# A change to a kernel

A Trainium2 kernel in Tile. Each change is traced through the code before it is run; then its result is given, and at the end why.

## The inputs

From the reference program:

~~~python
D_MODEL = 1024
BATCH = 1
SEQ = 512
DEPTH = 1
HEAD_DIM = 64
N_Q_HEADS = 8
N_KV_HEADS = 2
GQA_GROUP = N_Q_HEADS // N_KV_HEADS
D_ATTN = N_Q_HEADS * HEAD_DIM
D_KV = N_KV_HEADS * HEAD_DIM
N_CONV_GROUPS = 8
D_CONV = D_MODEL - D_ATTN
D_MIX = D_ATTN + D_CONV
D_IN = D_ATTN + 2 * D_KV + 3 * D_CONV
WINDOW = 128
BLOCK = 128
CONV_WIDTH = 3
D_FF = 2816
ROPE_THETA = 10000.0
EPS = 1e-6
N_MOD = 6
DEPTH_2 = 2
N_MIXERS = 2
CHUNK = 64
RMS_EPS = 1e-6
RWKV_HEAD = 64
RWKV_HEADS = D_MODEL // RWKV_HEAD
DECAY_LORA = max(32, int(round(1.8 * D_MODEL ** 0.5 / 32)) * 32)
A_LORA = max(32, int(round(1.8 * D_MODEL ** 0.5 / 32)) * 32)
GATE_LORA = max(32, int(round(0.6 * D_MODEL ** 0.8 / 32)) * 32)
GN_EPS = 64e-5
N_SHIFT_MIX = 6
SGU_BLOCK = 128
D_SGU = D_MODEL
SGU_GROUPS = 8
SGU_GROUP_DIM = D_SGU // SGU_GROUPS
LN_EPS = 1e-5
D_FF_2 = -(-8 * D_MODEL // (3 * 256)) * 256
N_A = (DEPTH_2 + 1) // N_MIXERS + (0 if N_MIXERS == 2 else 0)
N_B = DEPTH_2 // N_MIXERS
def setup_inputs(seed=0):
    out = dict(first_inputs(seed))
    for name, value in second_inputs(seed + 1).items():
        if name != "x":
            out[name + "_2"] = value
    return out
def setup_inputs(seed=0):
    import zlib
    import numpy as np
    out = dict(_drawn_inputs(seed))
    spreads = {}
    factors = {'attn_sinks': 3.502, 'ffn_conv_b': 6.948, 'sgu_b_in_2': 4.075, 'sgu_ln_b_2': 7.987}
    for name, (base, spread) in spreads.items():
        noise = np.random.default_rng([zlib.crc32(name.encode()), seed]).standard_normal(out[name].shape)
        drawn = base * np.exp(spread * noise) if base else spread * noise
        out[name] = __import__('jax').numpy.asarray(drawn.astype(out[name].dtype))
    for name, factor in factors.items():
        out[name] = (out[name] * factor).astype(out[name].dtype)
    return out
~~~

## The kernel

This version passes the check below. Parts that the changes do not touch are left out, as marked.

~~~python
import math
from contextlib import ExitStack
import numpy as np
import concourse.bass as bass
import concourse.tile as tile
from concourse import mybir
F32 = mybir.dt.float32
F32R = mybir.dt.float32r
I32 = mybir.dt.int32
AF = mybir.ActivationFunctionType
ALU = mybir.AluOpType
AX = mybir.AxisListType
P = 128
T = 512
NB = 4
D = 1024
KD = 8
FF = 2816
# ... lines 19 to 29 left out
C_ID = 0
# ... lines 31 to 68 left out
def build(ctx, tc, I, out):
    nc = tc.nc
    V, S, G, TE = nc.vector, nc.scalar, nc.gpsimd, nc.tensor
    cst = ctx.enter_context(tc.tile_pool(name="cst", bufs=1))
    padp = ctx.enter_context(tc.tile_pool(name="padp", bufs=8))
    sml = ctx.enter_context(tc.tile_pool(name="sml", bufs=6))
    pmm = ctx.enter_context(tc.tile_pool(name="pmm", bufs=4, space=bass.MemoryType.PSUM))
# ... lines 76 to 78 left out
    def open_region(name, nbig, raw=4, hl=5):
        x = ExitStack()
        reg["x"] = x
        reg["big"] = x.enter_context(tc.tile_pool(name=f"big{name}", bufs=nbig, reuse_waits="tile"))
        reg["wp"] = x.enter_context(tc.tile_pool(name=f"wp{name}", bufs=hl, reuse_waits="tile"))
# ... lines 84 to 86 left out
    def T2(name, dt=F32, shape=None):
        return reg["big"].tile(shape or [P, T], dt, tag="t", name=name)
    def PM(name, shape=None):
        return pmm.tile(shape or [P, T], F32, tag="mm", name=name)
    def PS(name, shape=None):
        return psm.tile(shape or [P, T], F32, tag="sm", name=name)
    def PQ(name, shape=None):
        return pqm.tile(shape or [P, T], F32, tag="pq", name=name)
    def small(name, n, bufs=None):
        return sml.tile([P, n], F32, tag=f"s{n}", name=name)
    colsf = cst.tile([P, NCOL], F32, name="cols")
    nc.sync.dma_start(out=colsf, in_=I["cols"])
    con = cst.tile([P, C_END], F32, name="con")
    nc.scalar.dma_start(out=con, in_=I["consts"])
    ident = con[:, C_ID : C_ID + P]
    posi = T2("posi", I32)
    nc.scalar.dma_start(out=posi, in_=I["positions"].to_broadcast([P, T]))
    ones = cst.tile([P, P], F32, name="ones")
# ... lines 105 to 115 stand in the diff
        o = COL[name] + i
        return colsf[:, o : o + 1]
    def split(src, name):
        hi = T2(name + "h", F32R)
        lo = T2(name + "l", F32R)
        S.copy(hi, src)
        V.tensor_tensor(out=lo, in0=src, in1=hi, op=ALU.subtract)
        return hi, lo
    def wchunk(W, k0, nk, c0, ncol, name, rows=P):
        raw = reg["wp"].tile([P, nk, ncol], F32, tag="raw", name=name + "r", bufs=reg["raw"])
        w = max(ncol, P)
        hi = reg["wp"].tile([P, nk, w], F32R, tag="hi", name=name + "h")
        lo = reg["wp"].tile([P, nk, w], F32R, tag="lo", name=name + "l")
        if rows == P:
            src = W[k0 * P : (k0 + nk) * P, c0 : c0 + ncol].rearrange("(k p) c -> p k c", p=P)
            nc.sync.dma_start(out=raw, in_=src)
        else:
            nc.sync.dma_start(out=raw[:rows, 0, :], in_=W[k0 : k0 + rows, c0 : c0 + ncol])
        if w > ncol:
            G.memset(hi[:, :, ncol:].bitcast(F32), 0.0)
            G.memset(lo[:, :, ncol:].bitcast(F32), 0.0)
        S.copy(hi[:rows, :, :ncol], raw[:rows])
        V.tensor_tensor(out=lo[:rows, :, :ncol], in0=raw[:rows], in1=hi[:rows, :, :ncol], op=ALU.subtract)
        return hi, lo
    def dense(hs, W, c0, name, ncol=256, k0=0, swap=False):
        nk = len(hs)
        nm = max(1, ncol // P)
        if swap:
            pss = [PM(f"{name}p{m}", [P, 2, 256]) for m in range(2)]
        else:
            pss = [PM(f"{name}p{m}") for m in range(nm)]
        if swap:
            ws = [wchunk(W, k0 + kc, 4, c0, ncol, f"{name}w{kc}") for kc in range(0, nk, 4)]
            for b in range(NB):
                o = pss[b // 2][:, b % 2, :]
                bs = slice(b * P, (b + 1) * P)
                for k in range(nk):
                    hh, hl = hs[k]
                    wh, wl = ws[k // 4]
# ... lines 155 to 158 left out
        for kc in range(0, nk, 4):
            n = min(4, nk - kc)
            wh, wl = wchunk(W, k0 + kc, n, c0, ncol, f"{name}w{kc}")
            for m in range(nm):
                ms = slice(m * P, (m + 1) * P)
                for k in range(n):
                    hh, hl = hs[kc + k]
                    first, last = kc + k == 0, kc + k == nk - 1
# ... lines 167 to 170 left out
    HALF = (slice(0, 256), slice(256, 512))
    def dense_multi(specs, post, name, halves=False, pre=None):
        pss = [[PM(f"{name}{i}p{m}") for m in range(2)] for i in range(len(specs))]
        ws = {}
        nk = len(specs[0][0])
        def block(i, kc, sl):
            hs, W, c0, k0 = specs[i]
            n = min(4, nk - kc)
            if (i, kc) not in ws:
                ws[i, kc] = wchunk(W, (k0 + kc) % (W.shape[0] // P), n, c0, 256, f"{name}w{i}{kc}")
            wh, wl = ws[i, kc]
            for m in range(2):
                ms = slice(m * P, (m + 1) * P)
                o = pss[i][m][:, sl]
                for k in range(n):
                    hh, hl = hs[kc + k]
                    TE.matmul(o, wl[:, k, ms], hh[:, sl], start=kc + k == 0, stop=False)
                    TE.matmul(o, wh[:, k, ms], hl[:, sl], start=False, stop=False)
                    TE.matmul(o, wh[:, k, ms], hh[:, sl], start=False, stop=kc + k == nk - 1)
                if kc + n == nk:
                    post(i, m, pss[i][m], sl)
        if halves:
            for sl in HALF:
                for i in range(len(specs)):
                    for kc in range(0, nk, 4):
                        block(i, kc, sl)
        else:
            for kc in range(0, nk, 4):
                if pre:
# ... lines 200 to 254 stand in the diff
    modT = cst.tile([P, 48], F32, name="modT")
    ada = I["ada_w"]
    def ada_chunk(g, nv=5, merge=True):
        ps = PQ(f"psada{g}", [P, 2])
        raws = []
        for kk in range(4):
            raw = reg["big"].tile([P, 2, 256], F32, tag="ada", name=f"ada{g}_{kk}", bufs=10)
            nc.sync.dma_start(out=raw, in_=ada[kk * 256 : (kk + 1) * 256, g * 256 : (g + 1) * 256].rearrange("(k p) c -> p k c", p=P))
            raws.append(raw)
        va = reg["big"].tile([P, 256], F32, tag="adav", name=f"adav{g}", bufs=2)
        vb = reg["big"].tile([P, 256], F32, tag="adab", name=f"adab{g}", bufs=2)
        for k in range(KD):
            src, ck = raws[k // 2][:, k % 2, :], cact[:, k : k + 1]
            on_v = (k + 1) * nv // KD > k * nv // KD
            if on_v and k == (KD - 1) // nv:
                V.tensor_scalar(out=va, in0=src, scalar1=ck, scalar2=None, op0=ALU.mult)
            elif on_v:
                V.scalar_tensor_tensor(out=va, in0=src, scalar=ck, in1=va, op0=ALU.mult, op1=ALU.add)
            elif k == 0:
                S.activation(out=vb, in_=src, func=AF.Copy, scale=ck)
            else:
                vc = reg["big"].tile([P, 256], F32, tag="adac", name=f"adac{g}{k}", bufs=2)
                S.activation(out=vc, in_=src, func=AF.Copy, scale=ck)
                G.tensor_tensor(out=vb, in0=vb, in1=vc, op=ALU.add)
        if merge:
            V.tensor_tensor(out=va, in0=va, in1=vb, op=ALU.add)
        for q in range(2):
            TE.matmul(ps[:, q : q + 1], va[:, q * P : (q + 1) * P], ones[:, 0:1], start=True, stop=merge)
            if not merge:
                TE.matmul(ps[:, q : q + 1], vb[:, q * P : (q + 1) * P], ones[:, 0:1], start=False, stop=True)
        V.tensor_tensor(out=modT[:, g * 2 : (g + 1) * 2], in0=ps, in1=colsf[:, COL["ada_b"] + 2 * g : COL["ada_b"] + 2 * g + 2], op=ALU.add)
    SH1, SC1, G1, SH2, SC2, G2 = range(6)
    def mod(i, k):
# ... lines 288 to 306 stand in the diff
        ada_chunk(q, 4, False)
        qs = slice(2 * q, 2 * q + 2)
# ... lines 309 to 315 stand in the diff
    G.tensor_tensor(out=ang, in0=ang, in1=con[:, C_INV : C_INV + 1].to_broadcast([P, T]), op=ALU.mult)
    V.tensor_scalar(out=n_, in0=ang, scalar1=1.0 / TWO_PI, scalar2=con[:, C_INV + 2 : C_INV + 3], op0=ALU.mult, op1=ALU.add)
    V.tensor_scalar(out=n_, in0=n_, scalar1=MAGIC, scalar2=-MAGIC, op0=ALU.add, op1=ALU.add)
    src = ang
    for cw in (CW1, CW2, CW3, CW4):
        S.activation(out=u_, in_=n_, func=AF.Copy, scale=cw)
        G.tensor_tensor(out=t_, in0=src, in1=u_, op=ALU.subtract)
        src = t_
    V.tensor_scalar(out=t_, in0=t_, scalar1=con[:, C_INV + 3 : C_INV + 4], scalar2=3.1415925, op0=ALU.add, op1=ALU.min)
    V.tensor_scalar(out=t_, in0=t_, scalar1=-3.1415925, scalar2=None, op0=ALU.max)
    S.activation(out=n_, in_=t_, func=AF.Sin, scale=con[:, C_INV + 1 : C_INV + 2])
# ... lines 327 to 330 left out
    w_in = I["w_in"]
    def rope(ps, bias, name, scale=None):
        xq = T2(name + "x")
        S.activation(out=xq, in_=ps, func=AF.Identity, bias=bias)
# ... lines 335 to 338 left out
        V.tensor_tensor(out=xq, in0=xq, in1=ctab, op=ALU.mult)
        G.tensor_tensor(out=rt, in0=rt, in1=stab, op=ALU.mult)
        V.tensor_tensor(out=xq, in0=xq, in1=rt, op=ALU.add)
# ... lines 342 to 358 left out
        t_ = T2(f"kd{g}")
# ... lines 360 to 362 left out
    ps = PS("vtp", [P, NB, P])
# ... lines 364 to 370 left out
    V.tensor_scalar(out=nsink, in0=sinkb, scalar1=-1.0, scalar2=None, op0=ALU.mult)
    amask = con[:, C_MAT : C_MAT + 256]
    ssa = cst.tile([P, 2, NB], F32, name="ssa")
    yat = [T2(f"yat{n}", shape=[P, 8, 64]) for n in range(NB)]
    def attn_scores(n, g):
        nk = 256 if n else 128
# ... lines 377 to 390 left out
        V.scalar_tensor_tensor(out=nm, in0=mx, scalar=-1.0, in1=nsink[:, 4 * g : 4 * g + 4], op0=ALU.mult, op1=ALU.min)
        es = small(f"es{n}{g}", 4)
        V.tensor_tensor(out=es, in0=sk, in1=nm, op=ALU.add)
# ... lines 394 to 398 left out
        S.activation(out=es, in_=es, func=AF.Exp)
        V.tensor_tensor(out=den, in0=den, in1=es, op=ALU.add)
# ... lines 401 to 416 left out
        V.tensor_tensor(out=y, in0=yp, in1=den.unsqueeze(2).to_broadcast([P, 4, 64]), op=ALU.mult)
        jk = T2("jk", shape=[P, 4, 64])
        S.activation(out=jk, in_=y, func=AF.Square, accum_out=ssa[:, g, n : n + 1])
# ... lines 420 to 428 left out
    def pad_tile(name, npad):
        t_ = padp.tile([P, 516], F32, tag="pad", name=name)
        if npad:
            G.memset(t_[:, 0:npad], 0.0)
        return t_
# ... lines 434 to 441 left out
    for cg in range(2):
        attn_step()
        pss = dense(hs, w_in, 768 + cg * 256, f"gb{cg}")
# ... lines 445 to 450 left out
        pss = dense(hs, w_in, 1792 + cg * 256, f"xs{cg}")
        cv = []
        for m in range(2):
# ... lines 454 to 459 left out
            V.scalar_tensor_tensor(out=t_, in0=pt[:, 0:T], scalar=col("conv_w", j), in1=t_, op0=ALU.mult, op1=ALU.add)
            cv.append(t_)
        attn_step()
        pss = dense(hs, w_in, 1280 + cg * 256, f"gc{cg}")
        for m in range(2):
            j = 2 * cg + m
            V.scalar_tensor_tensor(out=cv[m], in0=pss[m], scalar=col("b_in", 10 + j), in1=cv[m], op0=ALU.add, op1=ALU.mult)
            mmacc(cacc, cv[m], j == 0)
            ycv.append(cv[m])
        for g in range(2):
            ada_chunk(8 + 2 * cg + g)
    attn_step()
    attn_step()
    ysp = [None] * 8
    def mix_norm(kc):
        if kc == 0:
            R = bcast(rstd(cacc, 512, 1e-6, "rc"), "Rc")
            for k in range(4):
# ... lines 478 to 513 stand in the diff
            fs = []
            for f in range(f0, f1, 2):
                gt = []
                def ev(i, m, ps, sl):
                    if sl.stop < T:
                        return
                    if i == 0:
                        gt.append(act(ps, f + m))
                    else:
                        V.tensor_tensor(out=gt[m], in0=ps, in1=gt[m], op=ALU.mult)
                        fs.append(split(gt[m], f"{name}f{f + m}"))
                if f == 0:
                    dense_multi([(hs, Wg, go, 0), (hs, Wu, uo, 0)], ev, f"{name}a", halves=True)
                else:
                    dense_multi([(hs, Wg, go + f * P, 0)], ev, f"{name}g{f}")
# ... lines 529 to 539 stand in the diff
        t_ = T2(f"gt{f}")
        V.tensor_scalar(out=t_, in0=gp[:, 2 : 2 + T], scalar1=col("ffn_conv_w", 44 + f), scalar2=col("ffn_conv_b", f), op0=ALU.mult, op1=ALU.add)
        V.scalar_tensor_tensor(out=t_, in0=gp[:, 1 : 1 + T], scalar=col("ffn_conv_w", 22 + f), in1=t_, op0=ALU.mult, op1=ALU.add)
        V.scalar_tensor_tensor(out=t_, in0=gp[:, 0:T], scalar=col("ffn_conv_w", f), in1=t_, op0=ALU.mult, op1=ALU.add)
        S.activation(out=t_, in_=t_, func=AF.Silu)
        return t_
    def act_silu(ps, f):
# ... lines 547 to 590 stand in the diff
    ydr = nc.dram_tensor("yspill", (KD, P, T), F32).ap()
    gdr = nc.dram_tensor("gspill", (2, P, T), F32).ap()
    BS = 32
    NBK = P // BS
    NP_ = 16 * NBK
    dgt = nc.dram_tensor("dg", (4, NBK, 16, BS, BS), F32).ap()
    dtt = nc.dram_tensor("dt", (4, 2, NBK, 16, BS, BS), F32).ap()
    wr = I["rwkv_w_rkv_2"]
    nka = cst.tile([P, 8], F32, name="nka")
    V.tensor_scalar(out=nka, in0=colsf[:, COL["rwkv_k_a_2"] : COL["rwkv_k_a_2"] + 8], scalar1=-1.0, scalar2=1.0, op0=ALU.mult, op1=ALU.add)
    rks = cst.tile([P, 8, 2], F32, name="rks")
    for a in range(2):
        V.tensor_scalar(out=rks[:, :, a], in0=colsf[:, COL["rwkv_r_k_2"] : COL["rwkv_r_k_2"] + 8], scalar1=con[:, C_SEL + a : C_SEL + a + 1], scalar2=None, op0=ALU.mult)
    mnegs = cst.tile([P, 64], F32, name="mnegs")
    bons = cst.tile([P, 64], F32, name="bons")
    facs = cst.tile([P, 32], F32, name="facs")
# ... lines 607 to 609 left out
    rwa = rwx.enter_context(tc.tile_pool(name="rwa", bufs=1))
    inx = ExitStack()
    mxp = inx.enter_context(tc.tile_pool(name="mxp", bufs=1))
    reg["wp"] = inx.enter_context(tc.tile_pool(name="wpb", bufs=2))
    reg["raw"] = 3
    def R2(pool, tag, name, bufs=1, dt=F32, shape=None):
        return pool.tile(shape or [P, T], dt, tag=tag, name=name, bufs=bufs)
    def split_to(src, hi, lo, eng):
        S.copy(hi, src)
        eng.tensor_tensor(out=lo, in0=src, in1=hi, op=ALU.subtract)
# ... lines 620 to 622 left out
        t_ = R2(mxp, "xx", f"xx{k}", 8)
        G.tensor_tensor(out=t_, in0=hp_[k][:, 0:T], in1=hp_[k][:, 1 : 1 + T], op=ALU.subtract)
# ... lines 625 to 632 left out
    def kr_group(m_, w, g, dst, name):
        pss = dense(m_, w, g * 256, f"{name}{g}")
# ... lines 635 to 641 left out
    def prep(j, pool, sfx):
# ... lines 643 to 663 left out
        S.activation(out=sg[:, :, 1:], in_=v4(pw), func=AF.Sigmoid, bias=col("rwkv_w0_2", j))
        at = R2(rwa, "at", f"at{j}")
        pa = lora(1, ma, f"pa{j}")
        S.activation(out=at, in_=pa, func=AF.Sigmoid, bias=col("rwkv_a0_2", j))
        kk = R2(rwa, "kk", f"kk{j}")
        V.tensor_scalar(out=kk, in0=kj, scalar1=col("rwkv_k_k_2", j), scalar2=None, op0=ALU.mult)
        sq = R2(rwa, "sq", f"sq{j}")
        S.activation(out=sq, in_=kk, func=AF.Square)
# ... lines 672 to 675 left out
        V.tensor_tensor(out=dd, in0=sg, in1=sg[:, :, 64:65].to_broadcast([P, NB, 129]), op=ALU.subtract)
        e1 = pad5(f"e1{j}")
        e2 = pad5(f"e2{j}")
        S.activation(out=e1, in_=dd, func=AF.Exp, scale=-RE)
        S.activation(out=e2, in_=dd, func=AF.Exp, scale=RE)
        k2 = R2(rwa, "k2", f"k2{j}")
        V.tensor_scalar(out=k2, in0=at, scalar1=col("rwkv_k_a_2", j), scalar2=nka[:, j : j + 1], op0=ALU.mult, op1=ALU.add)
        V.tensor_tensor(out=k2, in0=k2, in1=kj, op=ALU.mult)
        V.tensor_tensor(out=at, in0=kk, in1=at, op=ALU.mult)
        rk = R2(rwa, "rk", f"rk{j}")
        V.tensor_tensor(out=rk, in0=rj, in1=k2, op=ALU.mult)
        ps = PQ(f"psn{j}", [P, 2, NB, 2])
# ... lines 688 to 692 left out
        V.tensor_scalar(out=mneg, in0=ps[:, 0].rearrange("p a b -> p (a b)"), scalar1=1e-24, scalar2=-1.0, op0=ALU.max, op1=ALU.mult)
# ... lines 694 to 698 left out
        be = R2(pool, "be" + sfx, f"be{j}", 4 if not sfx else 2, shape=[P, NB, P])
        kh = R2(pool, "kh" + sfx, f"kh{j}", 4 if not sfx else 2, shape=[P, NB, P])
        for hf in range(2):
            hs_ = slice(2 * hf, 2 * hf + 2)
            V.tensor_tensor(out=arl[hf][:, :, 0, :], in0=v4(kk)[:, hs_, :], in1=e1[:, hs_, 0:P], op=ALU.mult)
        V.tensor_tensor(out=be, in0=v4(at), in1=e2[:, :, 1:], op=ALU.mult)
        st.update(ar=arl, be=be, kh=kh, fac=facs[:, 4 * j : 4 * j + 4], mneg=mneg, bon=bon)
        pst[j] = st
        n2 = []
        for a in range(2):
# ... lines 709 to 716 left out
            for n in range(NBK):
                bs = slice(BS * n, BS * n + BS)
# ... lines 719 to 722 left out
        for hf in range(2):
            hs_ = slice(2 * hf, 2 * hf + 2)
            V.tensor_tensor(out=arl[hf][:, :, 1, :], in0=v4(rj)[:, hs_, :], in1=e1[:, hs_, 1:], op=ALU.mult)
        V.tensor_tensor(out=kh, in0=v4(k2), in1=e2[:, :, 1:], op=ALU.mult)
        V.tensor_tensor(out=st["fac"][:, 0:3], in0=e1[:, 0:3, P], in1=e2[:, 1:4, 0], op=ALU.mult)
# ... lines 728 to 755 left out
        lo, hi = slice(0, 64), slice(64, 128)
# ... lines 757 to 791 left out
    def chain(j):
# ... lines 793 to 818 left out
        nxt = score_a(0)
        yield
        for ch in range(NB):
# ... lines 822 to 841 left out
            if ch < NB - 1:
                nxt = score_a(ch + 1)
# ... lines 844 to 875 left out
        V.tensor_scalar(out=va, in0=mv[:, :, 1], scalar1=64e-5, scalar2=None, op0=ALU.add)
        rs = small(f"rs{j}", 8)
        G.tensor_tensor(out=rs, in0=va, in1=mhalf, op=ALU.pow)
        yield
        V.tensor_tensor(out=yv, in0=yv, in1=mv[:, :, 0:1].to_broadcast([P, 8, 64]), op=ALU.subtract)
        V.tensor_tensor(out=yv, in0=yv, in1=rs.unsqueeze(2).to_broadcast([P, 8, 64]), op=ALU.mult)
        G.tensor_tensor(out=Y, in0=Y, in1=gw.unsqueeze(1).to_broadcast([P, NB, P]), op=ALU.mult)
# ... lines 883 to 887 left out
        V.tensor_tensor(out=yv, in0=yv, in1=bv, op=ALU.add)
# ... lines 889 to 892 left out
        S.activation(out=yt_, in_=pt, func=AF.Identity, bias=col("rwkv_gn_b_2", j))
# ... lines 894 to 907 left out
    def mid(c, w, ncol, c0, name, m_):
# ... lines 909 to 911 left out
    t_ = R2(mxp, "ev", "tw", 2)
    S.activation(out=t_, in_=pw, func=AF.Tanh)
# ... lines 914 to 916 left out
    t_ = R2(mxp, "ev", "ta", 2)
# ... lines 918 to 922 left out
    def dense_rest():
# ... lines 924 to 928 left out
        for i_, (c0, nc_) in enumerate(((0, 128), (128, 32))):
# ... lines 930 to 935 left out
        for g in range(4):
            pss = dense(mv_, wr[2], g * 256, f"rv{g}", swap=True)
# ... lines 938 to 952 left out
    rwp = rwpx.enter_context(tc.tile_pool(name="rwp", bufs=2))
# ... lines 954 to 963 left out
    def ahead(b):
        p, sx = (rwp, "B") if b == 2 else (rwa, "")
# ... lines 966 to 979 left out
    for i_ in range(2):
        t_ = T2(f"tg{i_}")
        nc.sync.dma_start(out=t_, in_=gdr[i_])
        mg.append(split(t_, f"mg{i_}"))
    ysp = []
    for j in range(KD):
        g2h, g2l = wchunk(I["rwkv_g2_2"], 0, 1, j * P, P, f"g2_{j}")
        g3h, g3l = wchunk(I["rwkv_g2_2"], 128, 1, j * P, P, f"g3_{j}", rows=32)
        pg = PM(f"pg{j}")
        for i_, (rows, wh, wl, mm) in enumerate(((128, g2h, g2l, mg[0]), (32, g3h, g3l, mg[1]))):
            TE.matmul(pg, wl[:rows, 0, :], mm[0][:rows], start=i_ == 0, stop=False)
            TE.matmul(pg, wh[:rows, 0, :], mm[1][:rows], start=False, stop=False)
            TE.matmul(pg, wh[:rows, 0, :], mm[0][:rows], start=False, stop=i_ == 1)
        yl = T2(f"yl{j}")
# ... lines 994 to 1055 stand in the diff
    wsn = [T2(f"wsn{q}", shape=[P, 4, P]) for q in range(2)]
    for q in range(2):
        nc.scalar.dma_start(out=wsn[q], in_=I["sgu_ws_2"][q * 4 : (q + 1) * 4].rearrange("g i j -> i g j"))
        ps = PS(f"wsp{q}", [P, 4, P])
        for g in range(4):
# ... lines 1061 to 1071 stand in the diff
    bsb = rowb(I["sgu_bs_2"].flatten(), "bsb")
    vv = [[T2(f"sv{b}{q}") for q in range(2)] for b in range(NB)]
    def sgu_v(gs):
        ws = [[wchunk(w_s, kc, 4, 1024 + g * 256, 256, f"sv{g}w{kc}") for kc in (0, 4)] for g in gs]
        pss = [[PM(f"sv{g}p{m}", [P, 2, 256]) for m in range(2)] for g in gs]
        for b in range(NB):
            bs = slice(b * P, (b + 1) * P)
            for i, g in enumerate(gs):
                o = pss[i][b // 2][:, b % 2, :]
                for k in range(KD):
                    hh, hl = hs[k]
                    wh, wl = ws[i][k // 4]
                    TE.matmul(o, hh[:, bs], wl[:, k % 4, :], start=k == 0, stop=False)
                    TE.matmul(o, hl[:, bs], wh[:, k % 4, :], start=False, stop=False)
                    TE.matmul(o, hh[:, bs], wh[:, k % 4, :], start=False, stop=k == KD - 1)
# ... lines 1087 to 1093 left out
    for b in range(NB):
# ... lines 1095 to 1098 left out
        V.bn_aggr(out=mv, in_=st6)
        V.tensor_scalar(out=mv[:, 1:2], in0=mv[:, 1:2], scalar1=1e-5, scalar2=None, op0=ALU.add)
        rs = small(f"lrs{b}", 1)
        G.tensor_tensor(out=rs, in0=mv[:, 1:2], in1=mhalf[:, 0:1], op=ALU.pow)
        for q in range(2):
            V.tensor_scalar(out=vv[b][q], in0=vv[b][q], scalar1=mv[:, 0:1], scalar2=rs, op0=ALU.subtract, op1=ALU.mult)
            V.tensor_tensor(out=vv[b][q], in0=vv[b][q], in1=lnw[q], op=ALU.mult)
            G.tensor_tensor(out=vv[b][q], in0=vv[b][q], in1=lnb[q], op=ALU.add)
    ut = []
    for g in range(4):
        pss = dense(hs, w_s, g * 256, f"su{g}")
        for m in range(2):
            t_ = T2(f"su{2 * g + m}")
            S.activation(out=t_, in_=pss[m], func=AF.Gelu, bias=col("sgu_b_in_2", 2 * g + m))
            ut.append(t_)
    ysp = []
    for g in range(8):
        ps = PS(f"sps{g}", [P, NB, P])
        for b in range(NB):
            TE.matmul(ps[:, b, :], vv[b][g // 4][:, (g % 4) * P : (g % 4 + 1) * P], wst_[g // 4][:, g % 4, :], start=True, stop=True)
        t_ = T2(f"sgt{g}", shape=[P, NB, P])
        V.tensor_tensor(out=t_, in0=ps, in1=bsb[g // 4][:, (g % 4) * P : (g % 4 + 1) * P].unsqueeze(1).to_broadcast([P, NB, P]), op=ALU.add)
        tf = t_.rearrange("p a b -> p (a b)")
# ... lines 1122 to 1131 stand in the diff
]
_KEEP = {"positions", "attn_sinks", "rwkv_gn_w_2"}
def host_arrays(inputs):
    arrays = {}
    for name in _INS:
        a = np.ascontiguousarray(inputs[name])
        if a.dtype.kind in "iu":
            a = a.astype(np.int32)
        if a.ndim > 1 and a.shape[0] == 1 and name not in _KEEP:
# ... lines 1141 to 1147 stand in the diff
def kernel(**inputs):
    import concourse.bacc as _bacc
    from concourse.bass_utils import run_bass_kernel_spmd as _run
# ... lines 1151 to 1159 stand in the diff
~~~

## The check

Each version is built for the chip and then run in the instruction-level simulator with its race detector on. The run must end, and the outputs must be finite and agree with the reference within bounds. A version can fail by a data race, a semaphore race, a deadlock, NaN or inf, wrong values, a read of memory that it has not written, or a refusal by the build. The simulator fills memory that was never written with NaN and refuses most reads of bytes that still belong to an earlier tile. Tile gives a tile its slot at its first write; tiles of one tag take their slots in the order in which the code first writes them, while other ready work may be reordered; a deadlock over slots is found when the kernel is built.

## Change 1, to the kernel above

~~~diff
--- before.py
+++ after.py
@@ -105,11 +105,14 @@
     V.memset(ones, 1.0)
     mhalf = cst.tile([P, 8], F32, name="mhalf")
     V.memset(mhalf, -0.5)
-    xT = []
-    for k in range(KD):
-        t_ = T2(f"x{k}")
-        nc.sync.dma_start(out=t_, in_=I["xt"][k * P : (k + 1) * P, :])
-        xT.append(t_)
+    xk = []
+    for b in range(NB):
+        row = []
+        for c in range(2):
+            t_ = T2(f"x{b}{c}")
+            nc.sync.dma_start(out=t_, in_=I["x"][b * P : (b + 1) * P, c * 512 : (c + 1) * 512])
+            row.append(t_)
+        xk.append(row)
     cact = cst.tile([P, 8], F32, name="cact")
     S.activation(out=cact, in_=colsf[:, COL["c"] : COL["c"] + 8], func=AF.Silu)
     def col(name, i=0):
@@ -200,55 +203,86 @@
                     pre(kc)
                 for i in range(len(specs)):
                     block(i, kc, slice(0, T))
-    class SumSq:
-        def __init__(self, name, n=KD):
-            self.name, self.n, self.acc, self.last = name, n, T2(name + "acc"), None
-        def add(self, k, src, sl):
-            if k == 0:
-                S.activation(out=self.acc[:, sl], in_=src[:, sl], func=AF.Square)
-                return
-            sq = T2("sq")
-            S.activation(out=sq[:, sl], in_=src[:, sl], func=AF.Square)
-            if k < self.n - 1:
-                G.tensor_tensor(out=self.acc[:, sl], in0=self.acc[:, sl], in1=sq[:, sl], op=ALU.add)
-            else:
-                self.last = sq
-        def total(self, sl):
-            w = (sl.stop - sl.start) // P
-            ps = PS(self.name + "s", [P, w])
-            for b in range(w):
-                bs = slice(sl.start + b * P, sl.start + (b + 1) * P)
-                TE.matmul(ps[:, b : b + 1], self.acc[:, bs], ones[:, 0:1], start=True, stop=False)
-                TE.matmul(ps[:, b : b + 1], self.last[:, bs], ones[:, 0:1], start=False, stop=True)
-            return ps
-        def rstd(self, sl, d, eps):
-            w = (sl.stop - sl.start) // P
-            v = small(self.name + "v", w)
-            V.tensor_scalar(out=v, in0=self.total(sl), scalar1=1.0 / d, scalar2=eps, op0=ALU.mult, op1=ALU.add)
-            return rpow(v, self.name + "r", w)
+    def rpow(v, name, n=NB):
+        r = small(name, n)
+        G.tensor_tensor(out=r, in0=v, in1=mhalf[:, :n], op=ALU.pow)
+        return r
+    def mean_pow(s0, s1, d, eps, name, n=1):
+        v = small(name + "v", n)
+        V.tensor_tensor(out=v, in0=s0, in1=s1, op=ALU.add)
+        V.tensor_scalar(out=v, in0=v, scalar1=1.0 / d, scalar2=eps, op0=ALU.mult, op1=ALU.add)
+        return rpow(v, name + "r", n)
+    def square_sum(src, acc):
+        junk = T2("junk")
+        S.activation(out=junk, in_=src, func=AF.Square, accum_out=acc)
+    def diag(r, name):
+        t_ = sml.tile([P, P], F32, tag="diag", name=name, bufs=4)
+        V.tensor_scalar(out=t_, in0=ident, scalar1=r, scalar2=None, op0=ALU.mult)
+        return t_
+    def to_features(src, ds, blocks, evac, name):
+        w = len(blocks) * P
+        sl = slice(blocks[0] * P, blocks[0] * P + w)
+        for kp in range(4):
+            ps = PS(f"{name}{kp}", [P, 2, 256])
+            for j in range(2):
+                k = 2 * kp + j
+                for i, b in enumerate(blocks):
+                    TE.matmul(ps[:, j, i * P : (i + 1) * P], src[b][k // 4][:, (k % 4) * P : (k % 4 + 1) * P], ds[b], start=True, stop=True)
+            for j in range(2):
+                evac(2 * kp + j, ps[:, j, :w], sl)
+    def produce(fs, W, k0, post, name, last=False, pre=None):
+        nk = len(fs)
+        nw = W.shape[0] // P
+        for c in range(2):
+            pss = [PM(f"{name}{c}p{b}") for b in range(NB)]
+            ws = {}
+            for blocks in ((0,), (1,), (2,), (3,)) if last and c else (range(NB),):
+                for kc in range(0, nk, 2):
+                    n = min(2, nk - kc)
+                    if pre and c == 0:
+                        pre(kc)
+                    if kc not in ws:
+                        ws[kc] = wchunk(W, (k0 + kc) % nw, n, c * 512, 512, f"{name}{c}w{kc}")
+                    wh, wl = ws[kc]
+                    for b in blocks:
+                        bs = slice(b * P, (b + 1) * P)
+                        for k in range(n):
+                            hh, hl = fs[kc + k]
+                            f, l = kc + k == 0, kc + k == nk - 1
+                            TE.matmul(pss[b], hh[:, bs], wl[:, k, :], start=f, stop=False)
+                            TE.matmul(pss[b], hl[:, bs], wh[:, k, :], start=False, stop=False)
+                            TE.matmul(pss[b], hh[:, bs], wh[:, k, :], start=False, stop=l)
+                        if kc + n == nk:
+                            post(b, c, pss[b])
     def bcast(r, name, w=NB):
         R = PS(name, [P, w * P])
         for b in range(w):
             TE.matmul(R[:, b * P : (b + 1) * P], r[:, b : b + 1].to_broadcast([P, P]), ident, start=True, stop=True)
         return R
-    def rpow(v, name, n=NB):
-        r = small(name, n)
-        G.tensor_tensor(out=r, in0=v, in1=mhalf[:, :n], op=ALU.pow)
-        return r
-    def mmacc(acc, src, first, sq_eng=None):
+    def mod_row(i, name):
+        o = []
+        for c in range(2):
+            R = bcast(modT[:, i * 8 + c * 4 : i * 8 + c * 4 + 4], f"{name}{c}")
+            t_ = T2(f"{name}row{c}")
+            S.copy(t_, R)
+            o.append(t_)
+        return o
+    def rowb(ap, name):
+        o = [T2(f"{name}{q}") for q in range(2)]
+        for q in range(2):
+            nc.scalar.dma_start(out=o[q], in_=ap[q * 512 : (q + 1) * 512].unsqueeze(0).to_broadcast([P, 512]))
+        return o
+    def mmacc(acc, src, first):
         if first:
             S.activation(out=acc, in_=src, func=AF.Square)
         else:
             sq = T2("sq")
             S.activation(out=sq, in_=src, func=AF.Square)
             G.tensor_tensor(out=acc, in0=acc, in1=sq, op=ALU.add)
-    def colsum(acc, name):
-        ps = PS(name, [P, NB])
+    def rstd(acc, d, eps, name):
+        ps = PS(name + "s", [P, NB])
         for b in range(NB):
             TE.matmul(ps[:, b : b + 1], acc[:, b * P : (b + 1) * P], ones[:, 0:1], start=True, stop=True)
-        return ps
-    def rstd(acc, d, eps, name):
-        ps = colsum(acc, name + "s")
         v = small(name + "v", NB)
         V.tensor_scalar(out=v, in0=ps, scalar1=1.0 / d, scalar2=eps, op0=ALU.mult, op1=ALU.add)
         return rpow(v, name + "r")
@@ -288,19 +322,25 @@
         return modT[:, i * 8 + k : i * 8 + k + 1]
     gs1 = cst.tile([P, 8], F32, name="gs1")
     gs2 = cst.tile([P, 8], F32, name="gs2")
-    sacc = T2("sacc")
+    ss = small("ss", 8)
+    for b in range(NB):
+        for c in range(2):
+            square_sum(xk[b][c], ss[:, c * 4 + b : c * 4 + b + 1])
+    r = mean_pow(ss[:, 0:4], ss[:, 4:8], D, 1e-6, "x", NB)
+    ds = [diag(r[:, b : b + 1], f"xd{b}") for b in range(NB)]
+    xn = []
     for k in range(KD):
-        t_ = T2(f"xsq{k}") if k else sacc
-        S.activation(out=t_, in_=xT[k], func=AF.Square)
-        if k:
-            V.tensor_tensor(out=sacc, in0=sacc, in1=t_, op=ALU.add)
-    R = bcast(rstd(sacc, D, 1e-6, "xr"), "R1")
-    def affine_split(src, R, s, sh, hi, lo, sl, name):
-        t_ = T2(name)
-        V.scalar_tensor_tensor(out=t_[:, sl], in0=src[:, sl], scalar=s, in1=R, op0=ALU.mult, op1=ALU.mult)
-        S.activation(out=hi[:, sl], in_=t_[:, sl], func=AF.Identity, bias=sh)
-        V.scalar_tensor_tensor(out=lo[:, sl], in0=t_[:, sl], scalar=sh, in1=hi[:, sl], op0=ALU.add, op1=ALU.subtract)
-    ALL = slice(0, T)
+        ps = PS(f"xtp{k}")
+        for b in range(NB):
+            TE.matmul(ps[:, b * P : (b + 1) * P], xk[b][k // 4][:, (k % 4) * P : (k % 4 + 1) * P], ds[b], start=True, stop=True)
+        t_ = T2(f"xn{k}")
+        S.copy(t_, ps)
+        xn.append(t_)
+    def affine_split(src, s, sh, hi, lo, eng, name):
+        t_ = T2(name)[:, : src.shape[-1]]
+        S.activation(out=hi, in_=src, func=AF.Identity, scale=s, bias=sh)
+        V.tensor_scalar(out=t_, in0=src, scalar1=s, scalar2=sh, op0=ALU.mult, op1=ALU.add)
+        eng.tensor_tensor(out=lo, in0=t_, in1=hi, op=ALU.subtract)
     hs = []
     for q in range(4):
         ada_chunk(4 + q, 4, False)
@@ -309,7 +349,7 @@
         V.scalar_tensor_tensor(out=gs1[:, qs], in0=modT[:, 8 + 2 * q : 10 + 2 * q], scalar=1.0, in1=colsf[:, COL["norm1_g"] + 2 * q : COL["norm1_g"] + 2 * q + 2], op0=ALU.add, op1=ALU.mult)
         for k in range(2 * q, 2 * q + 2):
             hi, lo = T2(f"h1_{k}h", F32R), T2(f"h1_{k}l", F32R)
-            affine_split(xT[k], R, gs1[:, k : k + 1], mod(SH1, k), hi, lo, ALL, f"h1_{k}t")
+            affine_split(xn[k], gs1[:, k : k + 1], mod(SH1, k), hi, lo, G if k % 2 else V, f"h1_{k}t")
             hs.append((hi, lo))
     ang, n_, t_, u_ = [reg["big"].tile([P, T], F32, tag="rope", name=f"rope{i}", bufs=4) for i in range(4)]
     G.tensor_copy(ang, posi)
@@ -478,36 +518,38 @@
                 V.scalar_tensor_tensor(out=ycv[k], in0=ycv[k], scalar=col("out_norm_conv_g", k), in1=R, op0=ALU.mult, op1=ALU.mult)
                 ysp[k] = split(ycv[k], f"yc{k}")
             return
-        sa = small("sa", NB)
-        V.tensor_tensor(out=sa, in0=ssa[:, 0, :], in1=ssa[:, 1, :], op=ALU.add)
-        V.tensor_scalar(out=sa, in0=sa, scalar1=1.0 / 512, scalar2=1e-6, op0=ALU.mult, op1=ALU.add)
-        ra = rpow(sa, "ra")
-        for b in range(NB):
-            V.tensor_scalar(out=yat[b], in0=yat[b], scalar1=ra[:, b : b + 1], scalar2=None, op0=ALU.mult)
+        ra = mean_pow(ssa[:, 0, :], ssa[:, 1, :], 512, 1e-6, "ra", NB)
+        ds = [diag(ra[:, b : b + 1], f"rad{b}") for b in range(NB)]
         for k in range(4):
             ps = PS(f"yatp{k}")
             for b in range(NB):
-                TE.transpose(ps[:, b * P : (b + 1) * P], yat[b].rearrange("p a c -> p (a c)")[:, k * P : (k + 1) * P], ident)
-            t_ = T2(f"yan{k}")
-            V.tensor_scalar(out=t_, in0=ps, scalar1=col("out_norm_attn_g", k), scalar2=None, op0=ALU.mult)
-            ysp[4 + k] = split(t_, f"ya{k}")
-    sum2 = SumSq("n2")
-    def wo_post(k, ps, sl):
-        V.scalar_tensor_tensor(out=xT[k][:, sl], in0=ps[:, sl], scalar=mod(G1, k), in1=xT[k][:, sl], op0=ALU.mult, op1=ALU.add)
-        sum2.add(k, xT[k], sl)
-    dense_multi([(ysp, I["w_o"], g * 256, 4) for g in range(2)], lambda i, m, ps, sl: wo_post(2 * i + m, ps, sl), "wo", pre=mix_norm)
+                TE.matmul(ps[:, b * P : (b + 1) * P], yat[b].rearrange("p a c -> p (a c)")[:, k * P : (k + 1) * P], ds[b], start=True, stop=True)
+            hi, lo = T2(f"ya{k}h", F32R), T2(f"ya{k}l", F32R)
+            g_ = col("out_norm_attn_g", k)
+            S.activation(out=hi, in_=ps, func=AF.Copy, scale=g_)
+            V.scalar_tensor_tensor(out=lo, in0=ps, scalar=g_, in1=hi, op0=ALU.mult, op1=ALU.subtract)
+            ysp[4 + k] = (hi, lo)
+    def two_sums(name):
+        t_ = cst.tile([P, NB, 2], F32, name=name)
+        return t_
+    g1row = mod_row(G1, "g1")
     for g in range(12, 20):
         ada_chunk(g)
     V.scalar_tensor_tensor(out=gs2, in0=modT[:, 32:40], scalar=1.0, in1=colsf[:, COL["norm2_g"] : COL["norm2_g"] + 8], op0=ALU.add, op1=ALU.mult)
     hs = [(T2(f"h2_{k}h", F32R), T2(f"h2_{k}l", F32R)) for k in range(KD)]
-    def wo_half(i, m, ps, sl):
-        k = 4 + 2 * i + m
-        wo_post(k, ps, sl)
-        if k == KD - 1:
-            R = bcast(sum2.rstd(sl, D, 1e-6), "R2", 2)
-            for k in range(KD):
-                affine_split(xT[k], R, gs2[:, k : k + 1], mod(SH2, k), *hs[k], sl, f"h2_{k}t")
-    dense_multi([(ysp, I["w_o"], g * 256, 4) for g in (2, 3)], wo_half, "wp", halves=True)
+    sx1 = two_sums("sx1")
+    ds1 = {}
+    def wo_post(b, c, ps):
+        t_ = T2("wot")
+        V.tensor_tensor(out=t_, in0=ps, in1=g1row[c], op=ALU.mult)
+        (V if c else G).tensor_tensor(out=xk[b][c], in0=xk[b][c], in1=t_, op=ALU.add)
+        square_sum(xk[b][c], sx1[:, b, c : c + 1])
+        if c == 0:
+            return
+        ds1[b] = diag(mean_pow(sx1[:, b, 0:1], sx1[:, b, 1:2], D, 1e-6, f"n2{b}"), f"n2d{b}")
+        if b % 2:
+            to_features(xk, ds1, (b - 1, b), lambda k, ps, sl: affine_split(ps, gs2[:, k : k + 1], mod(SH2, k), hs[k][0][:, sl], hs[k][1][:, sl], G if k % 2 else V, f"h2_{k}t"), f"n2t{b}")
+    produce(ysp, I["w_o"], 4, wo_post, "wo", last=True, pre=lambda kc: mix_norm(kc) if kc in (0, 4) else None)
     FSPLIT = [(0, 8), (8, 16), (16, 22)]
     def ffn(hs, Wg, go, Wu, uo, Wd, act, post, name, mid=None):
         for hf, (f0, f1) in enumerate(FSPLIT):
@@ -529,11 +571,7 @@
                     dense_multi([(hs, Wu, uo + f * P, 0)], lambda i, m, ps, sl: ev(1, m, ps, sl), f"{name}u{f}")
                 if mid:
                     mid(f)
-            last = hf == len(FSPLIT) - 1
-            for g in range(2 if last else 4):
-                dense_multi([(fs, Wd, g * 256, f0)], lambda i, m, ps, sl: post(hf, 2 * g + m, ps, sl), f"{name}d{hf}{g}")
-            if last:
-                dense_multi([(fs, Wd, g * 256, f0) for g in (2, 3)], lambda i, m, ps, sl: post(hf, 4 + 2 * i + m, ps, sl), f"{name}e", halves=True)
+            produce(fs, Wd, f0, lambda b, c, ps: post(hf, b, c, ps), f"{name}d{hf}", last=hf == len(FSPLIT) - 1)
     def act_conv(ps, f):
         gp = pad_tile(f"gp{f}", 2)
         S.copy(gp[:, 2 : 2 + T], ps)
@@ -547,44 +585,50 @@
         t_ = T2(f"gs{f}")
         S.activation(out=t_, in_=ps, func=AF.Silu)
         return t_
-    sumf, sumg = SumSq("nf"), SumSq("ng")
     ng = lambda i, j, k: col("norm_gains_2", (i * 4 + j) * 8 + k)
-    xdr = nc.dram_tensor("xspill", (KD, P, T), F32).ap()
-    hp_ = []
+    xdr = nc.dram_tensor("xspill", (NB, 2, P, 512), F32).ap()
+    hp_ = [pad_tile(f"hp{k}", 1) for k in range(KD)]
     fgg = cst.tile([P, 8], F32, name="fgg")
     V.tensor_tensor(out=fgg, in0=colsf[:, COL["final_norm_g"] : COL["final_norm_g"] + 8], in1=colsf[:, COL["norm_gains_2"] : COL["norm_gains_2"] + 8], op=ALU.mult)
-    rfs = []
-    def post1(hf, k, ps, sl):
-        V.scalar_tensor_tensor(out=xT[k][:, sl], in0=ps[:, sl], scalar=mod(G2, k), in1=xT[k][:, sl], op0=ALU.mult, op1=ALU.add)
+    fgrow = rowb(I["final_norm_g"], "fg")
+    sxf, sxg = two_sums("sxf"), two_sums("sxg")
+    dsf = {}
+    g2row = []
+    def mid1(f):
+        if f < 8:
+            ada_chunk(20 + f // 2)
+        if f == 6:
+            g2row.extend(mod_row(G2, "g2"))
+    def post1(hf, b, c, ps):
+        t_ = T2("wdt")
+        x = xk[b][c]
+        last = hf == 2 and c
+        V.tensor_tensor(out=t_, in0=ps, in1=g2row[c], op=ALU.mult)
+        (V if last else G).tensor_tensor(out=x, in0=x, in1=t_, op=ALU.add)
         if hf < 2:
             return
-        sumf.add(k, xT[k], sl)
+        square_sum(x, sxf[:, b, c : c + 1])
         t_ = T2("xg")
-        V.tensor_scalar(out=t_[:, sl], in0=xT[k][:, sl], scalar1=col("final_norm_g", k), scalar2=None, op0=ALU.mult)
-        sumg.add(k, t_, sl)
-        if k < KD - 1:
+        (V if last else G).tensor_tensor(out=t_, in0=x, in1=fgrow[c], op=ALU.mult)
+        square_sum(t_, sxg[:, b, c : c + 1])
+        if c == 0:
             return
-        rf = sumf.rstd(sl, D, 1e-6)
-        rfs.append(rf)
-        v = small("rhv", 2)
-        V.tensor_tensor(out=v, in0=sumg.total(sl), in1=rf, op=ALU.mult)
-        V.tensor_tensor(out=v, in0=v, in1=rf, op=ALU.mult)
+        rf = mean_pow(sxf[:, b, 0:1], sxf[:, b, 1:2], D, 1e-6, f"rf{b}")
+        v = small("rhv", 1)
+        V.tensor_tensor(out=v, in0=sxg[:, b, 0:1], in1=sxg[:, b, 1:2], op=ALU.add)
+        for _ in range(2):
+            V.tensor_tensor(out=v, in0=v, in1=rf, op=ALU.mult)
         V.tensor_scalar(out=v, in0=v, scalar1=1.0 / D, scalar2=1e-6, op0=ALU.mult, op1=ALU.add)
-        rh = rpow(v, "rh", 2)
-        rr = small("rfh", 2)
-        G.tensor_tensor(out=rr, in0=rf, in1=rh, op=ALU.mult)
-        R = bcast(rr, "Rfh", 2)
-        for k in range(KD):
-            if sl.start == 0:
-                hp_.append(pad_tile(f"hp{k}", 1))
-            V.scalar_tensor_tensor(out=hp_[k][:, 1 + sl.start : 1 + sl.stop], in0=xT[k][:, sl], scalar=fgg[:, k : k + 1], in1=R, op0=ALU.mult, op1=ALU.mult)
-    ffn(hs, I["w_up"], 0, I["w_up"], FF, I["w_down"], act_conv, post1, "f1", mid=lambda f: ada_chunk(20 + f // 2) if f < 8 else None)
-    for i_, sl in enumerate(HALF):
-        Rf = bcast(rfs[i_], f"Rf{i_}", 2)
-        for k in range(KD):
-            V.scalar_tensor_tensor(out=xT[k][:, sl], in0=xT[k][:, sl], scalar=col("final_norm_g", k), in1=Rf, op0=ALU.mult, op1=ALU.mult)
-    for k in range(KD):
-        nc.scalar.dma_start(out=xdr[k], in_=xT[k])
+        rh = rpow(v, f"rh{b}", 1)
+        V.tensor_tensor(out=rh, in0=rh, in1=rf, op=ALU.mult)
+        dsf[b] = diag(rh, f"rhd{b}")
+        if b % 2:
+            to_features(xk, dsf, (b - 1, b), lambda k, ps, sl: S.activation(out=hp_[k][:, 1 + sl.start : 1 + sl.stop], in_=ps, func=AF.Copy, scale=fgg[:, k : k + 1]), f"hpt{b}")
+        for q in range(2):
+            t_ = T2(f"x2{b}{q}")
+            V.scalar_tensor_tensor(out=t_, in0=xk[b][q], scalar=rf, in1=fgrow[q], op0=ALU.mult, op1=ALU.mult)
+            nc.scalar.dma_start(out=xdr[b, q], in_=t_)
+    ffn(hs, I["w_up"], 0, I["w_up"], FF, I["w_down"], act_conv, post1, "f1", mid=mid1)
     kdr = nc.dram_tensor("kspill", (KD, P, T), F32).ap()
     rdr = nc.dram_tensor("rspill", (KD, P, T), F32).ap()
     vdr = nc.dram_tensor("vspill", (P, NB, D), F32).ap()
@@ -994,62 +1038,63 @@
         nc.sync.dma_start(out=yl, in_=ydr[j])
         V.tensor_tensor(out=yl, in0=pg, in1=yl, op=ALU.mult)
         ysp.append(split(yl, f"yg{j}"))
-    xT = []
-    for k in range(KD):
-        t_ = T2(f"xb{k}")
-        nc.scalar.dma_start(out=t_, in_=xdr[k])
-        xT.append(t_)
+    xk = []
+    for b in range(NB):
+        row = []
+        for c in range(2):
+            t_ = T2(f"xb{b}{c}")
+            nc.scalar.dma_start(out=t_, in_=xdr[b, c])
+            row.append(t_)
+        xk.append(row)
     class Resid:
         def __init__(self, i, nj, nxt, name):
-            self.i, self.nj, self.nxt, self.name = i, nj, nxt, name
-            self.hh = [None] * KD
-            self.sumh = SumSq(name + "h")
-            self.sumx = SumSq(name + "x") if nxt else None
-            self.hs = None
-        def put(self, k, ps, sl, add=False, sq=True):
-            if self.hh[k] is None:
-                self.hh[k] = T2(f"{self.name}h{k}")
-            h = self.hh[k]
-            if add:
-                V.tensor_tensor(out=h[:, sl], in0=ps[:, sl], in1=h[:, sl], op=ALU.add)
+            self.nxt, self.name = nxt, name
+            self.hh = [[T2(f"{name}h{b}{c}") for c in range(2)] for b in range(NB)]
+            self.row = rowb(I["norm_gains_2"][i, nj], name + "g")
+            self.sh, self.sx = two_sums(name + "sh"), two_sums(name + "sx")
+            self.ds = {}
+            if nxt:
+                self.hs = [(T2(f"{name}n{k}h", F32R), T2(f"{name}n{k}l", F32R)) for k in range(KD)]
+        def put(self, b, c, ps, first=True, last=True):
+            h = self.hh[b][c]
+            if first and not last:
+                S.copy(h, ps)
+                return
+            if first:
+                src = ps
             else:
-                S.copy(h[:, sl], ps[:, sl])
-            if sq:
-                self.sumh.add(k, h, sl)
-                if k == KD - 1:
-                    self.finish(sl)
-        def finish(self, sl):
-            name = self.name
-            R = bcast(self.sumh.rstd(sl, D, 1e-6), name + "R", (sl.stop - sl.start) // P)
-            for k in range(KD):
-                h = self.hh[k]
-                V.scalar_tensor_tensor(out=h[:, sl], in0=h[:, sl], scalar=ng(self.i, self.nj, k), in1=R, op0=ALU.mult, op1=ALU.mult)
-                (G if k % 3 == 1 else V).tensor_tensor(out=xT[k][:, sl], in0=xT[k][:, sl], in1=h[:, sl], op=ALU.add)
+                V.tensor_tensor(out=h, in0=ps, in1=h, op=ALU.add)
+                src = h
+            if last:
+                square_sum(src, self.sh[:, b, c : c + 1])
+                (V if c or first else G).tensor_tensor(out=h, in0=src, in1=self.row[c], op=ALU.mult)
+                if c:
+                    self.finish(b)
+        def evac(self, k, ps, sl):
+            hi, lo = self.hs[k]
+            g_ = ng(*self.nxt, k)
+            S.activation(out=hi[:, sl], in_=ps, func=AF.Copy, scale=g_)
+            V.scalar_tensor_tensor(out=lo[:, sl], in0=ps, scalar=g_, in1=hi[:, sl], op0=ALU.mult, op1=ALU.subtract)
+        def finish(self, b):
+            r = mean_pow(self.sh[:, b, 0:1], self.sh[:, b, 1:2], D, 1e-6, f"{self.name}r{b}")
+            for c in range(2):
+                x = xk[b][c]
+                V.scalar_tensor_tensor(out=x, in0=self.hh[b][c], scalar=r, in1=x, op0=ALU.mult, op1=ALU.add)
                 if self.nxt:
-                    self.sumx.add(k, xT[k], sl)
+                    square_sum(x, self.sx[:, b, c : c + 1])
                 else:
-                    nc.sync.dma_start(out=out[k * P : (k + 1) * P, sl], in_=xT[k][:, sl])
-            if not self.nxt:
-                return
-            if self.hs is None:
-                self.hs = [(T2(f"{name}n{k}h", F32R), T2(f"{name}n{k}l", F32R)) for k in range(KD)]
-            R = bcast(self.sumx.rstd(sl, D, 1e-6), name + "Q", (sl.stop - sl.start) // P)
-            for k in range(KD):
-                t_ = T2(f"{name}t{k}")
-                hi, lo = self.hs[k]
-                V.scalar_tensor_tensor(out=t_[:, sl], in0=xT[k][:, sl], scalar=ng(*self.nxt, k), in1=R, op0=ALU.mult, op1=ALU.mult)
-                S.copy(hi[:, sl], t_[:, sl])
-                (G if k % 2 else V).tensor_tensor(out=lo[:, sl], in0=t_[:, sl], in1=hi[:, sl], op=ALU.subtract)
-    def proj_out(ysp, W, name, res):
-        dense_multi([(ysp, W, g * 256, 0) for g in range(2)], lambda i, m, ps, sl: res.put(2 * i + m, ps, sl), name + "a")
-        dense_multi([(ysp, W, g * 256, 0) for g in (2, 3)], lambda i, m, ps, sl: res.put(4 + 2 * i + m, ps, sl), name + "b", halves=True)
+                    nc.sync.dma_start(out=out[b * P : (b + 1) * P, c * 512 : (c + 1) * 512], in_=x)
+            if self.nxt:
+                self.ds[b] = diag(mean_pow(self.sx[:, b, 0:1], self.sx[:, b, 1:2], D, 1e-6, f"{self.name}q{b}"), f"{self.name}d{b}")
+                if b % 2:
+                    to_features(xk, self.ds, (b - 1, b), self.evac, f"{self.name}t{b}")
     def ffn_block(hs, i, name, nxt):
         res = Resid(i, 3, nxt, name)
         ffn(hs, I["ffn_w_gate_2"][i], 0, I["ffn_w_up_2"][i], 0, I["ffn_w_down_2"][i], act_silu,
-            lambda hf, k, ps, sl: res.put(k, ps, sl, hf > 0, hf == 2), name)
-        return res.hs
+            lambda hf, b, c, ps: res.put(b, c, ps, hf == 0, hf == 2), name)
+        return res.hs if nxt else None
     res = Resid(0, 1, (0, 2), "ro")
-    proj_out(ysp, I["rwkv_w_o_2"], "rp", res)
+    produce(ysp, I["rwkv_w_o_2"], 0, res.put, "rp", last=True)
     hs = ffn_block(res.hs, 0, "fa", (1, 0))
     w_s = I["sgu_w_in_2"]
     wst_ = [T2(f"wst{q}", shape=[P, 4, P]) for q in range(2)]
@@ -1061,11 +1106,6 @@
             TE.transpose(ps[:, g, :], wsn[q][:, g, :], ident)
         S.copy(wst_[q], ps)
         G.memset(wst_[q][64:128, :, 0:64], 0.0)
-    def rowb(ap, name):
-        o = [T2(f"{name}{q}") for q in range(2)]
-        for q in range(2):
-            nc.scalar.dma_start(out=o[q], in_=ap[q * 512 : (q + 1) * 512].unsqueeze(0).to_broadcast([P, 512]))
-        return o
     bvb = rowb(I["sgu_b_in_2"].flatten()[1024:2048], "bvb")
     lnw = rowb(I["sgu_ln_w_2"].flatten(), "lnw")
     lnb = rowb(I["sgu_ln_b_2"].flatten(), "lnb")
@@ -1122,10 +1162,10 @@
         V.tensor_tensor(out=tf, in0=tf, in1=ut[g], op=ALU.mult)
         ysp.append(split(tf, f"sgs{g}"))
     res = Resid(1, 1, (1, 2), "so")
-    proj_out(ysp, I["sgu_w_out_2"], "sp", res)
+    produce(ysp, I["sgu_w_out_2"], 0, res.put, "sp", last=True)
     ffn_block(res.hs, 1, "fb", None)
 _INS = [
-    "positions", "ada_w", "w_in", "attn_sinks", "w_o", "w_up", "w_down", "rwkv_w_rkv_2",
+    "x", "positions", "final_norm_g", "norm_gains_2", "ada_w", "w_in", "attn_sinks", "w_o", "w_up", "w_down", "rwkv_w_rkv_2",
     "rwkv_w1_2", "rwkv_w2_2", "rwkv_a1_2", "rwkv_a2_2", "rwkv_g1_2", "rwkv_g2_2", "rwkv_gn_w_2",
     "rwkv_w_o_2", "sgu_w_in_2", "sgu_b_in_2", "sgu_ln_w_2", "sgu_ln_b_2", "sgu_ws_2", "sgu_bs_2",
     "sgu_w_out_2", "ffn_w_gate_2", "ffn_w_up_2", "ffn_w_down_2",
@@ -1141,7 +1181,6 @@
             a = a[0]
         arrays[name] = np.ascontiguousarray(a)
     arrays["consts"] = make_consts()
-    arrays["xt"] = np.ascontiguousarray(np.asarray(inputs["x"])[0].T)
     rows = np.concatenate([np.asarray(inputs[n]).reshape(k, P) for n, k in ROWS])
     arrays["cols"] = np.ascontiguousarray(rows.T)
     return arrays
@@ -1151,9 +1190,9 @@
     arrays = host_arrays(inputs)
     nc = _bacc.Bacc("TRN2", target_bir_lowering=False, num_devices=1)
     aps = {n: nc.dram_tensor(f"in_{n}", a.shape, mybir.dt.from_np(a.dtype), kind="ExternalInput").ap() for n, a in arrays.items()}
-    out = nc.dram_tensor("out_0", (D, T), F32, kind="ExternalOutput").ap()
+    out = nc.dram_tensor("out_0", (T, D), F32, kind="ExternalOutput").ap()
     with tile.TileContext(nc, schedule_with_timeline_sim=True) as tc:
         with ExitStack() as ctx:
             build(ctx, tc, aps, out)
     r = _run(nc, [{f"in_{n}": a for n, a in arrays.items()}], core_ids=[0])
-    return np.ascontiguousarray(r.results[0]["out_0"].T).reshape(1, T, D)
+    return r.results[0]["out_0"].reshape(1, T, D)
~~~

### Trace

1. The diff, in order.
   - Input load: eight `xT` feature tiles become `xk[b][c]` token tiles, tag "t", `[P,512]`.
   - `SumSq` goes; `mean_pow`, `square_sum`, `diag` (tag "diag", 4 bufs), `to_features` (PSUM "sm") and `produce` (PSUM "mm", weight tags raw/hi/lo) come. `mod_row` is new and `rowb` moves up.
   - First norm: `ss`, `ds`, `xn`, and a new `affine_split`.
   - Attention norm uses diagonal matmuls; `wo_post` works in token layout.
   - The down projection becomes `produce`.
   - `hp_` becomes a list built before the FFN; `post1`, `mid1`, `xdr` shape, `fgrow` and `g2row` change.
   - `Resid` works by (block, half).
   - Host: `x`, `final_norm_g` and `norm_gains_2` are inputs, and `out` is `(T, D)`.

2. Input and first norm. `xk[b][c]` holds tokens 128b..128b+127 and features 512c..512c+511. `ss` column c*4+b receives each sum; b=0,c=0 writes 0, b=1,c=1 writes 5, b=3,c=1 writes 7, so all eight are written before `ss[:, 0:4]` and `ss[:, 4:8]` are read. Four diagonals are live on four "diag" slots. For k=5, `xk[b][1][:, 128:256]` is features 640..767, which is right. Result: `src.T @ diag(r)`, a scaled transpose. Closed.

3. Do several `start=True` matmuls in one bank hurt? `to_features` writes four disjoint 128-column ranges, each by a single matmul. The Trainium skill's PSUM page states that `first_mm` clears bits and not data, and nothing accumulates here. Harmless.

4. `produce` for "wo": nk=8, nw=8, k0=4. Chunks kc=0,2,4,6 start at rows 4,6,0,2 in units of 128; none wraps. `mix_norm(0)` fills `ysp[0..3]` before kc=0, `mix_norm(4)` fills `ysp[4..7]` before kc=4, and `ysp[kc + k]` is read after `pre`. For c=0 four "mm" banks are live and `post` drains all at kc=6; c=1 takes them again. For c=1 with `last`, four chunks stay live on `hl=5` slots, each `[P,2,512]` fp32, the same 4 KiB as the earlier `[P,4,256]`. An output row is 512 fp32, one bank. For the third FFN part nk=6, k0=16, so rows reach 21 of 22. No fault.

5. Engines. The G operations in `wo_post`, `post1` and `put` take `xk`, `t_`, `fgrow`, `self.row` or `h`; is one of them PSUM? In `put`, G is chosen only when `c or first` is false, and then `src = h`, which is SBUF. In `affine_split`, `eng` reads `t_` and `hi`, both SBUF, and V and S alone read `ps`. GpSimd touches no PSUM.

6. `g2row`: `mid1` runs `ada_chunk(20..23)` at f=0,2,4,6, and after f=6 calls `mod_row(G2, ...)`, which reads modT 40..47. Chunk 23 wrote 46..47. The first `post1` comes after f0..7, so `g2row` has its two entries. Names and order hold.

7. Pad tiles. `padp` is `tc.tile_pool(name="padp", bufs=8)`. `pad_tile` takes `padp.tile([P, 516], F32, tag="pad", name=name)` and, with `npad` nonzero, does `G.memset(t_[:, 0:npad], 0.0)`. The change moves creation out of `post1`:
   `hp_ = [pad_tile(f"hp{k}", 1) for k in range(KD)]`
   This runs before `ffn(hs, I["w_up"], ...)`. Each has npad=1, so each has its first write there and takes a slot: hp0 to hp7, eight of eight slots.

8. Who else takes tag "pad" afterwards? `act_conv` starts with `gp = pad_tile(f"gp{f}", 2)`, and `ffn` calls `act(ps, f + m)` for f=0..21. gp0 is therefore the ninth pad tile of this stretch, written by its memset after hp0..hp7 in code order. It needs a slot freed by some hp tile (earlier conv pad tiles can leave, but they only make room for the eight hp tiles themselves).

9. When does an hp tile leave? Its accesses include the memset, the `S.activation(out=hp_[k][:, 1 + sl.start : ...])` inside `post1` at hf=2, c=1, b=1 and b=3, and the later read `hp_[k][:, 0:T]` and `hp_[k][:, 1 : 1 + T]` for `xx`. All but the memset depend on the sums of `xk` after the third down projection. That projection takes `fs`, whose gate is computed from gp0..gp21. The chain is: gp0 waits for hp0..hp7 to release; hp release waits for `post1` at hf=2; that waits for `fs`; `fs` waits for gp0. A cycle.

10. Can reordering escape it? First writes within one tag keep code order, so the hp memsets cannot fall behind gp0's. Would a free slot remain because an hp tile went unused? All eight k are written by `to_features` (kp 0..3, j 0..1) and all are read for `xx`. In the old code the hp tiles were first written inside `post1` at k=7, after every gp tile had been written, so the rotating gp tiles freed the slots. The cycle has no exit.

11. Remaining places. In `post1` tag s1 takes the sum, rf, rhv, the next sum and rh per block; rf is read last by the `x2` writes, before the next block's tiles in code order, within 6 slots. `Resid.finish` adds before squaring and `out` rows match `(T, D)`. `xdr[b, q]` is written and read with the same indices. The "t" slot count lies in lines left out, so its total cannot be formed.

12. Weighing: arithmetic, layouts and engines hold where printed. The one fault is the pad tag: eight long-lived hp tiles fill eight slots ahead of 22 gp tiles they depend on. It is met on every schedule, while the slots are allotted at build time. The forecast is a deadlock over slots, found before any run.

Verdict before the run: it deadlocks (chance of passing: 3 in 100).

### Result

The version deadlocked.

~~~text
DeadlockException: Deadlock detected!
Tile gp0_2630 (needed by I-2631, InstMemset from kernel.py::472) is waiting for a slot of tag 'pad' of pool 'padp' (bufs=8); all of that tag's slots are held by hp0_2446, hp1_2448, hp2_2450, hp3_2452, hp4_2454, hp5_2456, hp6_2458, hp7_2460.
Tile f1g20p0_2743 (needed by I-2751, InstMatmult from kernel.py::190) is waiting for a slot of tag 'mm' of pool 'pmm' (bufs=4); all of that tag's slots are held by f1a0p0_2470, f1a0p1_2471, f1a1p0_2472, f1a1p1_2473.
Tile f1g4w04h_2953 (needed by I-2956, InstTensorCopy from kernel.py::140) is waiting for a slot of tag 'hi' of pool 'wpa' (bufs=5); all of that tag's slots are held by f1g2w00h_2746, f1g2w04h_2776, f1g4w00h_2923, f1u2w00h_2824, f1u2w04h_2854.
Tile f1g6w04r_3129 (needed by I-3132, InstDMACopy from kernel.py::134) is waiting for a slot of tag 'raw' of pool 'wpa' (bufs=4); all of that tag's slots are held by f1g4w04r_2952, f1g6w00r_3099, f1u4w00r_3000, f1u4w04r_3030.
If the tiles on a line above must be live at the same time, raise bufs= for their tag or give some of them another tag.
  line 1194, in kernel: with tile.TileContext(nc, schedule_with_timeline_sim=True) as tc:
~~~

## Trying a fix

Steps 7 to 10 found this fault. The message's first line shows `gp0_2630` waiting for tag 'pad' of `padp` (bufs=8), with `hp0_2446` to `hp7_2460` holding all eight slots. The early `hp_` list set it off; a repair must first write those tiles after gp21.

~~~diff
--- before.py
+++ after.py
@@ -588,5 +588,5 @@
     ng = lambda i, j, k: col("norm_gains_2", (i * 4 + j) * 8 + k)
     xdr = nc.dram_tensor("xspill", (NB, 2, P, 512), F32).ap()
-    hp_ = [pad_tile(f"hp{k}", 1) for k in range(KD)]
+    hp_ = []
     fgg = cst.tile([P, 8], F32, name="fgg")
     V.tensor_tensor(out=fgg, in0=colsf[:, COL["final_norm_g"] : COL["final_norm_g"] + 8], in1=colsf[:, COL["norm_gains_2"] : COL["norm_gains_2"] + 8], op=ALU.mult)
@@ -623,4 +623,6 @@
         V.tensor_tensor(out=rh, in0=rh, in1=rf, op=ALU.mult)
         dsf[b] = diag(rh, f"rhd{b}")
+        if b == 1:
+            hp_.extend([pad_tile(f"hp{k}", 1) for k in range(KD)])
         if b % 2:
             to_features(xk, dsf, (b - 1, b), lambda k, ps, sl: S.activation(out=hp_[k][:, 1 + sl.start : 1 + sl.stop], in_=ps, func=AF.Copy, scale=fgg[:, k : k + 1]), f"hpt{b}")
~~~

With hf=2 and c=1, `post1` reaches b=1 once, before the first `to_features` writes `hp_`. By then gp0 to gp21 are all written and read in code order, so eight pad slots come free for eight tiles. No space is added. The remaining risk is a second shortage, most of all in tag "t", whose slot count stands in left-out lines, or a value error the deadlock hid. Both look less likely than a pass. Chance of passing: 80 in 100.

The patched version passed the check.

The pass confirms that moving the eight first writes to `post1` at b 1 cures the slot cycle, and that no further fault met the check; the patched version was not run on a chip. Nothing of the change is given up but the early `hp_` list. "A repair must first write those tiles after gp21" is false: the message also offers a larger `bufs=` or "another tag", at a cost in space. Neither was run.

## Why change 1 failed

The rule is that a tile takes its slot at its first write, and tiles of one tag are first written in code order. It comes from the stated check. Here the first write is the memset in `pad_tile`, so the place of that call decides the order.

The kernel before the change was protected because its `hp_.append(pad_tile(...))` stood inside `post1`, behind both returns: `if hf < 2:` and `if k < KD - 1:`. The first of them put it in the third part, after gp0 to gp21 had been written in code order; the second alone would not have, because k reaches 7 in every part.

On a chip. The build stops while the instructions are being ordered, so no program exists and nothing reaches a chip.

On a chip. The build stops while the instructions are being ordered, so no program exists and nothing reaches a chip.

The trace in hindsight. The forecast was right, by the real cause. Steps 7 to 10 decided it.

Step 11 is false where it says tag s1 takes "the sum, rf, rhv, the next sum and rh per block". Per block `post1` takes four s1 tiles: the sum, rf, rhv and rh. The second sum is formed in rhv itself. The 6 slots still suffice.

Step 9 is loose where it gives the third down projection an `fs` computed from gp0..gp21. `ffn` sets `fs = []` for each part, so the third list rests on gp16 to gp21 alone. The ring still closes, because `xk` also takes the first part, which needs gp0, and because gp16 cannot get its slot before gp0 in code order.

The trace did not foresee the queues on 'mm', 'hi' and 'raw', which are secondary: they are gone in the patched version, which leaves those tags alone. The doubt in step 11 about the "t" slot total rested on left-out lines. The patched version keeps those `T2` tiles, so its pass settles that they fit.

To carry over. When a change moves the creation and first memset of long-lived tiles ahead of a loop that draws on the same tag, count the slots they hold and check whether their release depends on tiles of that tag still to be written.
